# A change to a kernel

A Trainium2 kernel in raw Bass. Each change is traced through the code before it is run; then its result is given, and at the end why.

## The inputs

From the reference program:

~~~python
D_MODEL = 1024
BATCH = 1
SEQ = 256
DEPTH = 1
EPS = 1e-6
NEG_INF = -1e30
FORCE_BONUS = 1e4
NSA_HEADS = 8
NSA_KV_GROUPS = 2
NSA_HPG = NSA_HEADS // NSA_KV_GROUPS
NSA_HEAD_DIM = 64
CMP_BLOCK = 32
CMP_STRIDE = 16
CMP_HIDDEN = 128
SEL_BLOCK = 64
SEL_TOPK = 16
N_LOCAL_FORCED = 2
WINDOW = 512
SEL_Q_CHUNK = 64
Q_BLOCK = 128
MLA_HEADS = 8
MLA_Q_LORA = 256
MLA_KV_LORA = 128
MLA_NOPE_DIM = 64
MLA_ROPE_DIM = 32
MLA_V_DIM = 64
ROPE_THETA = 10000.0
PEER_HEADS = 8
PEER_N_KEYS = 128
PEER_N_EXPERTS = PEER_N_KEYS * PEER_N_KEYS
PEER_QUERY_DIM = 256
PEER_TOPK = 16
PEER_TOKEN_CHUNK = 256
NSA_Q_W = NSA_HEADS * NSA_HEAD_DIM
NSA_KV_W = NSA_KV_GROUPS * NSA_HEAD_DIM
NSA_GATE_W = 3 * NSA_HEADS
MLA_OUT_W = MLA_HEADS * MLA_V_DIM
IN_SPLITS = (NSA_Q_W, NSA_KV_W, NSA_KV_W, NSA_KV_W, NSA_KV_W, NSA_KV_W, NSA_KV_W, NSA_GATE_W,
             MLA_Q_LORA, MLA_KV_LORA, MLA_ROPE_DIM, D_MODEL, D_MODEL)
IN_WIDTH = sum(IN_SPLITS)
~~~

The reference program's inputs, by name, type and shape:

~~~text
x: float32 [1, 256, 1024]
positions: int32 [1, 256]
norm1_g: float32 [1, 1024]
w_in: float32 [1, 1024, 3768]
nsa_cmp_pos_k: float32 [1, 32, 64]
nsa_cmp_w1_k: float32 [1, 2048, 128]
nsa_cmp_w2_k: float32 [1, 128, 64]
nsa_cmp_pos_v: float32 [1, 32, 64]
nsa_cmp_w1_v: float32 [1, 2048, 128]
nsa_cmp_w2_v: float32 [1, 128, 64]
mla_q_norm_g: float32 [1, 256]
mla_kv_norm_g: float32 [1, 128]
mla_w_uq: float32 [1, 256, 768]
mla_w_ukv: float32 [1, 128, 1024]
w_branch_nsa: float32 [1, 512, 1024]
w_branch_mla: float32 [1, 512, 1024]
w_out: float32 [1, 1024, 1024]
norm2_g: float32 [1, 1024]
peer_w_query: float32 [1, 1024, 2048]
peer_sub_keys_1: float32 [1, 128, 128]
peer_sub_keys_2: float32 [1, 128, 128]
peer_expert_down: float32 [1, 16384, 1024]
peer_expert_up: float32 [1, 16384, 1024]
norm_f_g: float32 [1024]
~~~

## The kernel

This version passes the check below. Parts that the changes do not touch are left out, as marked.

~~~python
from contextlib import ExitStack
import numpy as np
import concourse.bass as bass
from concourse import mybir
F32 = mybir.dt.float32
U32 = mybir.dt.uint32
I32 = mybir.dt.int32
ALU = mybir.AluOpType
ACT = mybir.ActivationFunctionType
AXX = mybir.AxisListType.X
P = 128
DM = 1024
TOK = 256
NT = TOK // P
KC = DM // P
HD = 64
NH = 8
NCMP = TOK // 16
ROPE = 32
QKW = HD + ROPE
NK = 128
TOP = 16
EPS = 1e-6
NEG = -1e30
LOWEST = -3e38
GELU_C = 0.044715
GELU_S = float(np.sqrt(2.0 / np.pi))
RING = 8
SLOTS = TOP
STEPS = 2 * NH
LAST = STEPS - 1
DIAGS = SLOTS
LAG = 5
ADDED = (1, 3, 5, 7, 9)
HALVED = (11, 12, 13, 14, 15)
WEIGHED = [k for k in range(SLOTS) if k not in ADDED + HALVED]
TAIL = STEPS * SLOTS - SLOTS - LAG
C_KCMP, C_VCMP, C_KSEL, C_VSEL, C_KWIN, C_VWIN, C_GATE, C_CQ, C_GN = (
    512, 640, 768, 896, 1024, 1152, 1280, 1304, 1720)
MLA_W = 416
CHUNKS = [(C_CQ, MLA_W), (C_KCMP, 512), (C_KWIN, 280), (0, 512)] + [(C_GN + 512 * c, 512) for c in range(4)]
CHUNK_UNITS = (2, 7, 10, 14)
class Steps:
    def __init__(self, eng, sem):
        self.eng, self.sem, self.n, self.turn = eng, sem, 0, 0
    def link(self, ins):
        ins.then_inc(self.sem, 1)
        self.n += 1
        self.eng.wait_ge(self.sem, self.turn + self.n)
    def mark(self, ins):
        ins.then_inc(self.sem, 1)
        self.n += 1
    def wait(self):
        self.eng.wait_ge(self.sem, self.turn + self.n)
def bc(ap, dims):
    return bass.AP(ap.tensor, ap.offset, [list(ap.ap[0])] + [list(d) for d in dims])
def up_place(n):
    if n < TAIL:
        return False, n % RING, n // RING + 1
    i = n - TAIL
    turn, i = i // (2 * RING), i % (2 * RING)
    if i % 2:
        return True, i // 2, STEPS * SLOTS // RING + 1 + turn
    slot = (TAIL + i // 2) % RING
    return False, slot, (TAIL + i // 2) // RING + 1 + turn
def block_program(nc, a, out):
    ctx = ExitStack()
    with ctx:
        def sb(name, words, dt=F32):
            return ctx.enter_context(nc.sbuf_tensor(name, [P, words], dt))
        def sem(name):
            return ctx.enter_context(nc.semaphore(name))
        region_q = sb("region_q", 16384)
        region_w = sb("region_w", 16384)
# ... lines 75 to 87 left out
        banks = [ctx.enter_context(nc.psum_tensor(f"bank{i}", [P, 512], F32)) for i in range(4)]
        xn_ps = ctx.enter_context(nc.psum_tensor("xn_ps", [P, DM], F32))
        banks += [xn_ps[:, 0:512], xn_ps[:, 512:DM]]
        banks += [ctx.enter_context(nc.psum_tensor(f"bank{i}", [P, 512], F32)) for i in (6, 7)]
        def view(t, at, *dims):
            n = int(np.prod(dims))
            v = t[:, at:at + n]
            if len(dims) == 2:
                return v.rearrange("p (a b) -> p a b", a=dims[0])
            if len(dims) == 3:
                return v.rearrange("p (a b c) -> p a b c", a=dims[0], b=dims[1])
            return v
# ... lines 100 to 107 left out
        def chunk(c):
            return win[c % 2][:, 0:8 * CHUNKS[c][1]].rearrange("p (k n) -> p k n", k=KC)
        at = [8192]
        def in_q(*dims):
            v = view(region_q, at[0], *dims)
            at[0] += int(np.prod(dims))
            return v
# ... lines 115 to 127 left out
        def in_w(*dims):
            v = view(region_w, at[0], *dims)
            at[0] += int(np.prod(dims))
            return v
# ... lines 132 to 155 left out
        ring_dn = [gates[:, 0:1024], gates[:, 1024:2048], dn_spare[:, :], view(pool_bd, 5376, 1024)]
# ... lines 157 to 159 left out
        def in_b(*dims):
            v = view(pool_bd, at[0], *dims)
            at[0] += int(np.prod(dims))
            return v
# ... lines 164 to 168 left out
        VBD = in_b(512)
# ... lines 170 to 190 left out
        ab_f = in_b(2, TOP)
        r12 = in_b(2, TOP)
        soft, cof = (in_b(STEPS * TOP) for _ in range(2))
        hdn, dots = in_b(TOP), in_b(TOP)
        gel = in_b(3, TOP)
        diag = in_b(DIAGS, P)
        d_stat = in_b(16)
        assert at[0] <= 5376
        top_i = sb("top_i", 32, U32)
        pos_i = sb("pos_i", 16, U32)
        ab_i = sb("ab_i", 32, U32)
        chosen = sb("chosen", STEPS * TOP, U32)
        pos_i32 = sb("pos_i32", 2, I32)
        x_in = [sem(f"x_in{t}") for t in range(2)]
        win_in = [sem(f"win_in{b}") for b in range(2)]
        win_q_in = sem("win_q_in")
        win0_in = [sem(f"win0_in{k}") for k in range(KC)]
        win1_in = [sem(f"win1_in{h}") for h in range(2)]
        ones_ready = sem("ones_ready")
        gain_in, gain_mm, gain_held = sem("gain_in"), sem("gain_mm"), sem("gain_held")
        vec_in, mla_w_in, mla_w_packed, cmp_w_in, sk_sem, pos_in = (sem(n) for n in (
            "vec_in", "mla_w_in", "mla_w_packed", "cmp_w_in", "sk_sem", "pos_in"))
        wbn_in, wbm_in, wo_in, wq_in, gf_in = (sem(n) for n in ("wbn_in", "wbm_in", "wo_in", "wq_in", "gf_in"))
        wq01_in = sem("wq01_in")
        kk_in, wo_late_in = sem("kk_in"), sem("wo_late_in")
# ... lines 216 to 250 left out
        dn_in = [sem(f"dn_in{r}") for r in range(RING)]
        up_in = [sem(f"up_in{r}") for r in range(RING)]
# ... lines 253 to 258 left out
        GROUPS = [("sel", 0), ("win", 0), ("sel", 1), ("win", 1), ("mla", 0), ("mla", 1)]
        UNITS = [(kind, t, j) for kind, t in GROUPS for j in range(4)]
        def turned(n):
            group, j = n // 4, n % 4
            if UNITS[n][1] == 0:
                return PT_sb[(0, 1, None, None, 0, None)[group]], j
            return PT_sb[{2: (2, 0), 3: (1, 2), 5: (1, 0)}[group][j // 2]], j % 2
        def turned_after(n):
            group, pair = n // 4, n % 4 // 2
            return (0, 0, (0, 1)[pair], (2, 3)[pair], 3, (4, 5)[pair])[group]
        def out_bank(t):
            return banks[4 + t]
        def heads(kind, j):
            return (2 * j, 2 * j + 1) if kind == "mla" else (j, 4 + j)
        HALVES = (slice(0, HD), slice(HD, P))
        PARTS = 7
        FACTORS = 4
        GATE_MM = 4 * PARTS * FACTORS
        GATE_FOLD, GATE_HID, GATE_CMP, GATE_PRE = 8, 22, 40, 44
        def gate_upto(n):
            return min(GATE_MM, GATE_PRE + (GATE_MM - GATE_PRE) * (n + 1) // (len(UNITS) + 1))
        def x_part(t, kh):
            return xTv[:, 4 * kh:4 * kh + 4, t * P:(t + 1) * P]
        def w_part(c, kh, nh):
            return chunk(4 + c)[:, 4 * kh:4 * kh + 4, 256 * nh:256 * nh + 256]
        def gate_part(c, t, nh):
            return gt[:, t, 512 * c + 256 * nh:512 * c + 256 * nh + 256]
        def product(q):
            return banks[6 + q % 2][:, 0:256]
        def view_trig_in(v):
            return v[:, 3:5, :].rearrange("p c (t f) -> p c t f", t=2)
        def xt_bank(t, half):
            return ((2, 3), (0, 1))[t][half]
        def mg_bank(t, half):
            return ((4, 5), (0, 1))[t][half]
        def xt2_bank(t, half):
            return ((4, 5), (2, 3))[t][half]
        def wo_bank(t, half):
            return 2 + half
        def y_bank(t, n):
            return ((0, 1, 6, 7), (0, 1, 2, 3))[t][n]
        def tile_of(s):
            return s // NH
        def of_step(table, s, ranks=slice(0, TOP)):
            return table[:, bass.ds(s * TOP + ranks.start, ranks.stop - ranks.start)]
        def of_slot(table, s, k):
            return table[:, bass.ds(s * TOP + k, 1)]
        def expert_bank(s, half):
            return 2 * tile_of(s) + half
        w_in = a["w_in"]
        tok_rows = [slice(t * P, (t + 1) * P) for t in range(2)]
        def mla_gate(t, half):
            return gt[:, t, DM + half * 512:DM + (half + 1) * 512]
        xn1 = gt[:, 1, 0:DM]
        raw = [gt[:, t, 0:DM].rearrange("p (k n) -> p k n", k=KC) for t in range(2)]
        def out1(half):
            return gt[:, 1, DM + half * 512:DM + (half + 1) * 512]
        first_qT = [banks[6][:, 0:P], banks[7][:, 256:256 + P]]
        RSTD, GELU_C2, GELU_S1, HALF = 18, 36, 38, 40
        def per_token(what, t):
            return stat[:, bass.ds(what + t, 1)]
        cols = [slice(half * 512, (half + 1) * 512) for half in range(2)]
        def up_row(n, at=slice(0, DM)):
            low, slot, _ = up_place(n)
            return ring_dn[slot][:, at] if low else ring_up[:, slot, at]
        def up_landed(n):
            low, slot, count = up_place(n)
            return (dn_in if low else up_in)[slot], 16 * count
        block = ctx.enter_context(nc.Block())
        @block.sync
        def _(sp):
            def load_chunk(c):
                c0, n = CHUNKS[c]
                if c == 0:
                    for k in range(KC):
                        sp.dma_start(chunk(0)[:, k, :], w_in[k * P:(k + 1) * P, c0:c0 + n]).then_inc(win0_in[k], 16)
                    return
                if c == 1:
                    for half in range(2):
                        sp.dma_start(chunk(1)[:, :, 256 * half:256 * (half + 1)],
                                     w_in[:, c0 + 256 * half:c0 + 256 * (half + 1)].rearrange("(k p) n -> p k n", p=P)).then_inc(win1_in[half], 16)
                    return
                if c < 6:
                    sp.wait_ge(a_mm, CHUNK_UNITS[c - 2])
                else:
                    sp.wait_ge(g_mm, PARTS * (c - 5))
                if c != 3:
# ... lines 346 to 407 left out
        def _(pool):
# ... lines 409 to 412 left out
            def rstd(dst, src, n):
                own.link(pool.tensor_scalar(out=dst, in0=src, scalar1=1.0 / n, scalar2=EPS, op0=ALU.mult, op1=ALU.add))
                return pool.tensor_tensor(out=dst, in0=dst, in1=stat[:, 63:64], op=ALU.pow)
# ... lines 416 to 437 left out
            for h in range(NH - 1, -1, -1):
# ... lines 439 to 443 left out
                if h == 3:
                    for t in range(2):
                        for part, width in enumerate((256, 128)):
                            pool.wait_ge(ssq_mla, 2 * t + part + 1)
                            rstd(stat[:, 8 + 2 * t + part:9 + 2 * t + part], stat[:, 4 + 2 * t + part:5 + 2 * t + part], width).then_inc(rstd_mla, 1)
            pool.memset(qm, 0.0)
            pool.memset(km, 0.0).then_inc(clear, 1)
# ... lines 451 to 468 left out
            def add(out_, in0, in1, op=ALU.add):
                for k in range(4):
                    last = pool.tensor_tensor(out=out_[:, k, :], in0=in0[:, k, :], in1=in1[:, k, :], op=op)
                return last
# ... lines 473 to 494 left out
            def rstd_h(t):
                pool.wait_ge(ssq2, 2 * t + 2)
                own.link(pool.tensor_tensor(out=stat[:, 16 + t:17 + t], in0=stat[:, 32 + 2 * t:33 + 2 * t],
                                            in1=stat[:, 33 + 2 * t:34 + 2 * t], op=ALU.add))
                of_h = per_token(RSTD, t)
                own.link(rstd(of_h, stat[:, 16 + t:17 + t], DM))
                pool.tensor_scalar(out=per_token(GELU_C2, t), in0=of_h, scalar1=of_h, scalar2=GELU_C, op0=ALU.mult, op1=ALU.mult).then_inc(rstd2, 1)
                pool.tensor_scalar(out=per_token(GELU_S1, t), in0=of_h, scalar1=GELU_S, scalar2=None, op0=ALU.mult).then_inc(rstd2, 1)
                pool.tensor_scalar(out=per_token(HALF, t), in0=of_h, scalar1=0.5, scalar2=None, op0=ALU.mult).then_inc(rstd2, 1)
            rstd_h(0)
            def gather(row, arrived, table, k, s):
                pool.indirect_dma_start(
                    out=row, out_offset=None, in_=table,
                    in_offset=bass.IndirectOffsetOnAxis(ap=of_slot(chosen, s, k), axis=0)).then_inc(arrived, 16)
            def down(n):
                s, k = n // SLOTS, n % SLOTS
                if n == 0:
                    pool.wait_ge(best_ready, 1)
                elif n == 1:
                    pool.wait_ge(chosen_ready, 1)
                elif 0 < s < 2 and k % 8 == 0 or n == 8:
                    pool.wait_ge(chosen_ready, n // 8 + 1)
                elif k == 0:
                    pool.wait_ge(chosen_ready, s + 3)
                if n >= RING:
                    pool.wait_ge(dn_used, n - RING + 1)
                gather(ring_dn[k % RING], dn_in[k % RING], a["expert_down"], k, s)
            def up(n):
                s, k = n // SLOTS, n % SLOTS
                low, slot, turn = up_place(n)
                if n >= TAIL + 2 * RING:
                    pool.wait_ge(up_used, n - 2 * RING + 1)
                elif low:
                    pool.wait_ge(dn_used, (STEPS - 1) * SLOTS + RING + slot + 1)
                elif n >= TAIL:
                    pool.wait_ge(up_used, TAIL - RING + (n - TAIL) // 2 + 1)
                elif n >= RING:
                    pool.wait_ge(up_used, n - RING + 1)
                gather(up_row(n), up_landed(n)[0], a["expert_up"], k, s)
            for n in range(13):
                if n == RING // 2:
                    pool.wait_ge(y_mm, 6)
                down(n)
# ... lines 538 to 542 left out
            pool.wait_ge(wo_half, 1)
            for n in range(4, RING):
                up(n)
                down(14 + n)
            for n in range(22, 24):
                down(n)
            done = 16 + RING
            for n in range(RING, STEPS * SLOTS):
                if n == 4 * SLOTS:
                    rstd_h(1)
                if n == LAST * SLOTS:
                    pool.wait_ge(ssq3, 1)
                    rstd(stat[:, 26:27], stat[:, 24:25], DM).then_inc(rstd3, 1)
                up(n)
                for _ in range(2):
                    if done <= n + SLOTS + LAG and done < STEPS * SLOTS:
                        down(done)
                        done += 1
        @block.scalar
        def _(act):
            own = Steps(act, own_act)
            def copy(out_, in_, scale=1.0):
                return act.activation(out_, in_, ACT.Copy, scale=scale)
# ... lines 566 to 578 left out
            def a_unit(u, dst, cols=None, scale=1.0):
                act.wait_ge(a_mm, u + 1)
                w = cols or dst.shape[-1]
                return copy(dst, banks[6 + u % 2][:, 0:w], scale)
# ... lines 583 to 606 left out
            def by_rows(dst, b, n, scale=1.0):
                pairs = banks[b][:, :].rearrange("p (a b) -> p a b", a=2)
                for e, rows in enumerate(HALVES):
                    last = copy(dst[rows, 2 * n:2 * n + 2, e, :], pairs[rows], scale)
                last.then_inc(j_act, 1)
# ... lines 612 to 628 left out
            def gate_copy(c):
                act.wait_ge(g_mm, PARTS * c + 1)
                copy(gate_part(c, 1, 1), product(PARTS * c)).then_inc(g_act, 1)
            def gate_tanh(c):
                for t in (1, 0):
                    act.wait_ge(g_dve, 6 * c + 6 - t)
                    block_ = gt[:, t, 512 * c:512 * (c + 1)]
                    act.activation(block_, block_, ACT.Tanh, scale=0.5).then_inc(gate_ready, 1)
# ... lines 637 to 648 left out
            def turned_copy(n):
                w = 2 * (UNITS[n][1] + 1) * P
                to, place = turned(n)
                act.wait_ge(pt_mm, n + 1)
                if turned_after(n) > 0:
                    act.wait_ge(pv_mm, turned_after(n))
                copy(to[:, place * w:(place + 1) * w], banks[2 + n % 2][:, 0:w]).then_inc(pt_cp, 1)
            def outputT_copy(b):
                t, part = b % 2, b // 2
                act.wait_ge(pv_mm, (2, 4, 5, 6)[b])
                copy(oTv[:, 4 * part:4 * part + 4, tok_rows[t]], out_bank(t)[:, :].rearrange("p (a b) -> p a b", a=4)).then_inc(ot_cp, 1)
            N = len(UNITS)
            read, rest = PARTS + 1, 1
            for n, (kind, t, j) in enumerate(UNITS):
                if n >= 2:
                    act.wait_ge(pt_mm, n - 1)
                K = (t + 1) * P
# ... lines 666 to 687 left out
            def mergedT_copy(t):
                for half in range(2):
                    act.wait_ge(mg_mm, 2 * t + half + 1)
                    copy(xTv[:, 4 * half:4 * half + 4, tok_rows[t]],
                         banks[mg_bank(t, half)][:, :].rearrange("p (a b) -> p a b", a=4), 0.5).then_inc(mg_cp, 1)
            def square_h(t):
                for half in range(2):
                    act.wait_ge(h_ready, 2 * t + half + 1)
                    at_sum = 32 + 2 * t + half
                    act.activation(mla_gate(t, half), xs[:, t, cols[half]], ACT.Square, accum_out=stat[:, at_sum:at_sum + 1]).then_inc(ssq2, 1)
            def scaledT_copy(t):
                act.wait_ge(gain_held, 1)
                for half in range(2):
                    act.wait_ge(xt2_mm, 2 * t + half + 1)
                    for k in range(4):
                        last = copy(oTv[:, 4 * half + k, tok_rows[t]], banks[xt2_bank(t, half)][:, k * P:(k + 1) * P],
                                    g2c[:, 4 * half + k:4 * half + k + 1])
                    last.then_inc(xt2_cp, 1)
            def back_copy():
                for half in range(2):
                    act.wait_ge(back_mm, half + 1)
                    own.mark(copy(xn1[:, cols[half]], banks[xt2_bank(1, half)][:, :]))
            def fill_xn1():
                own.wait()
                act.wait_ge(dn_used, NH * SLOTS)
                for half in range(2):
                    copy(xn_ps[:, cols[half]], xn1[:, cols[half]]).then_inc(xn_in, 1)
            def first_query_copy():
                act.wait_ge(q_mm, 1)
                copy(q_T[:, 0:P], first_qT[0]).then_inc(qt_cp, 1)
            def query_copy(p):
                act.wait_ge(q_mm, p + 2)
                copy(q_tok, banks[6][:, 0:256]).then_inc(q_cp, 1)
            def queryT_copy(p):
                act.wait_ge(qt_mm, p)
                copy(q_T, banks[6][:, 256:512]).then_inc(qt_cp, 1)
            def softmax_exp(p):
                act.wait_ge(top_ready, p + 1)
                act.activation(of_step(soft, p), ts_v, ACT.Exp, bias=d_stat[:, 0:1], scale=per_token(RSTD, tile_of(p)),
                               accum_out=d_stat[:, 1:2]).then_inc(exp_ready, 1)
            def gelu_tanh(s):
                act.wait_ge(poly_ready, s + 1)
                act.activation(gel[:, 1, :], gel[:, 0, :], ACT.Tanh, scale=per_token(GELU_S1, tile_of(s))).then_inc(tanh_ready, 1)
            def diagonal(k, s):
                if k == 0:
                    act.wait_ge(cof_ready, s + 1)
                if s > 0:
                    act.wait_ge(up_used, (s - 1) * SLOTS + k + 1)
                act.activation(diag[:, k, :], ident[:, :], ACT.Copy, scale=of_slot(cof, s, k)).then_inc(diag_ready, 1)
            mergedT_copy(0)
            square_h(0)
# ... lines 739 to 786 left out
        def _(dve):
            own = Steps(dve, own_dve)
            link = own.link
            def rawT_copy(t, half):
                dve.wait_ge(xt_mm, 2 * t + half + 1)
                dve.tensor_tensor(out=raw[t][:, 4 * half:4 * half + 4, :],
                                  in0=banks[xt_bank(t, half)][:, :].rearrange("p (a b) -> p a b", a=4),
                                  in1=bc(g1c[:, 4 * half:4 * half + 1], [[1, 4], [0, P]]), op=ALU.mult).then_inc(xr_cp, 1)
            def normedT(t, half):
                if half == 0:
                    dve.wait_ge(rt_mm, t + 1)
                    dve.wait_ge(xr_cp, 2 * t + 2)
                dve.tensor_tensor(out=xTv[:, 4 * half:4 * half + 4, tok_rows[t]], in0=raw[t][:, 4 * half:4 * half + 4, :],
                                  in1=bc(banks[4 + t][:, 0:1], [[0, 4], [1, P]]), op=ALU.mult).then_inc(xt_cp, 1)
            def square_x(t):
                dve.wait_ge(x_in[t], 16)
                dve.tensor_tensor_reduce(out=gt[:, t, DM:DM + 512], in0=xs[:, t, 0:512], in1=xs[:, t, 0:512], scale=1.0 / DM, scalar=0.0,
                                         op0=ALU.mult, op1=ALU.add, accum_out=stat[:, t:t + 1]).then_inc(ssq[t], 1)
# ... lines 805 to 823 left out
            dve.wait_ge(id_ready, 1)
            dve.tensor_reduce(out=fold, in_=ident[:, :].rearrange("p (j n) -> p n j", j=4), axis=AXX, op=ALU.add).then_inc(fold_ready, 1)
            dve.wait_ge(pos_in, 16)
            dve.wait_ge(const_ready, 1)
# ... lines 828 to 957 left out
            def weighed(n):
                kind, t, j = UNITS[n]
                K = (t + 1) * P
# ... lines 961 to 973 left out
            N = len(UNITS)
            read = PARTS + 2
            for n in range(N + 3):
# ... lines 977 to 979 left out
                if n < N:
                    kind, t, j = UNITS[n]
                    K = (t + 1) * P
# ... lines 983 to 992 left out
            def gated(t, n):
                dve.wait_ge(y_mm, 4 * t + n + 1)
                part = gt[:, t, n * 512:(n + 1) * 512]
                dve.scalar_tensor_tensor(out=part, in0=part, scalar=1.0, in1=banks[y_bank(t, n)][:, :], op0=ALU.add,
                                         op1=ALU.mult).then_inc(y_used, 1)
            def merge(t, half):
                dve.wait_ge(y_used, 4 * t + half + 3)
                part = gt[:, t, cols[half]]
                dve.tensor_tensor(out=part, in0=part, in1=mla_gate(t, half), op=ALU.add).then_inc(merged, 1)
            def residual(t, half):
                if half == 0:
                    dve.wait_ge(x_back[t], 16)
                dve.wait_ge(wo_mm, 2 * t + half + 1)
                part = xs[:, t, cols[half]]
                dve.tensor_tensor(out=part, in0=part, in1=banks[wo_bank(t, half)][:, :], op=ALU.add).then_inc(h_ready, 1)
            def scaledT_copy(half):
                dve.wait_ge(xt2_mm, half + 1)
                dve.tensor_tensor(out=oTv[:, 4 * half:4 * half + 4, tok_rows[0]],
                                  in0=banks[xt2_bank(0, half)][:, :].rearrange("p (a b) -> p a b", a=4),
                                  in1=bc(g2c[:, 4 * half:4 * half + 1], [[1, 4], [0, P]]), op=ALU.mult).then_inc(xt2_cp, 1)
# ... lines 1013 to 1020 left out
            def top16(*searches):
                for values, index, src, scratch in searches:
                    own.mark(dve.max(values[:, 0:8], src))
                own.wait()
                yield
                for values, index, src, scratch in searches:
                    own.mark(dve.match_replace(scratch, values[:, 0:8], src, LOWEST))
                for values, index, src, scratch in searches:
                    own.mark(dve.max_index(index[:, 0:8], values[:, 0:8], src))
                own.wait()
                yield
                for values, index, src, scratch in searches:
                    own.mark(dve.max(values[:, 8:16], scratch))
                own.wait()
                yield
                for values, index, src, scratch in searches:
                    own.mark(dve.max_index(index[:, 8:16], values[:, 8:16], scratch))
                own.wait()
                yield
            def highest(p, t):
                dve.wait_ge(rstd2, 3 + 3 * t)
                dve.tensor_scalar(out=d_stat[:, 0:1], in0=ts_v[:, 0:1], scalar1=-1.0, scalar2=per_token(RSTD, t),
                                  op0=ALU.mult, op1=ALU.mult).then_inc(top_ready, 1)
            def decode(p, ranks, shift):
                n = 1 << shift
                ab3 = [v.rearrange("p (a b) -> p a b", a=2)[:, :, ranks] for v in (ab_i[:, :], ab_f.rearrange("p a b -> p (a b)"))]
                own.mark(dve.tensor_scalar(out=ab_i[:, ranks], in0=pos_i[:, ranks], scalar1=shift, scalar2=None, op0=ALU.logical_shift_right))
                own.mark(dve.tensor_scalar(out=ab_i[:, TOP + ranks.start:TOP + ranks.stop], in0=pos_i[:, ranks], scalar1=n - 1, scalar2=None,
                                           op0=ALU.bitwise_and))
                yield
                own.wait()
                own.mark(dve.tensor_copy(ab3[1], ab3[0]))
                yield
                own.wait()
                hot4 = hot[:, 0:2 * 8 * n].rearrange("p (h a b) -> p h a b", h=2, a=8)
                own.mark(dve.tensor_tensor(out=hot4, in0=bc(ab_f[:, 0, ranks.start:ranks.start + 1], [[TOP, 2], [1, 8], [0, n]]),
                                           in1=bc(io16[:, 0:1], [[0, 2], [0, 8], [1, n]]), op=ALU.is_equal))
                yield
                own.wait()
                own.mark(dve.tensor_tensor(out=hot4, in0=hot4, in1=bc(top_if[:, 0, 0:1], [[TOP, 2], [0, 8], [1, n]]), op=ALU.mult))
                yield
                own.wait()
                own.mark(dve.tensor_reduce(out=r12[:, :, ranks], in_=hot4, axis=AXX, op=ALU.add))
                yield
                own.wait()
                if p == 0:
                    ranks = slice(max(ranks.start, 1), ranks.stop)
                dve.scalar_tensor_tensor(out=of_step(chosen, p, ranks), in0=r12[:, 0, ranks], scalar=float(NK), in1=r12[:, 1, ranks],
                                         op0=ALU.mult, op1=ALU.add).then_inc(chosen_ready, 1)
                yield
            def choose_by_eight(p):
                best, rest = slice(0, 8), slice(8, 16)
                keys = [banks[7][:, half * NK:(half + 1) * NK] for half in range(2)]
                left = [scrap[:, half * NK:(half + 1) * NK] for half in range(2)]
                index = [top_i[:, half * TOP:(half + 1) * TOP] for half in range(2)]
                top_i3 = top_i[:, :].rearrange("p (a b) -> p a b", a=2)
                dve.wait_ge(key_mm, p + 1)
                for half in range(2):
                    own.mark(dve.max(top_v[:, half, best], keys[half]))
                yield
                own.wait()
                few = cand[:, 0:64]
                own.mark(dve.tensor_tensor(out=few.rearrange("p (a b) -> p a b", a=8), in0=bc(top_v[:, 0, 0:1], [[1, 8], [0, 8]]),
                                           in1=bc(top_v[:, 1, 0:1], [[0, 8], [1, 8]]), op=ALU.add))
                for half in range(2):
                    own.mark(dve.max_index(index[half][:, best], top_v[:, half, best], keys[half]))
                yield
                own.wait()
                if p > 0:
                    dve.wait_ge(exp_ready, p)
                own.mark(dve.tensor_copy(top_if[:, :, best], top_i3[:, :, best]))
                own.mark(dve.max(ts_v[:, best], few))
                yield
                own.wait()
                own.mark(dve.max_index(pos_i[:, best], ts_v[:, best], few))
                if p == 0:
                    dve.scalar_tensor_tensor(out=chosen[:, 0:1], in0=top_if[:, 0, 0:1], scalar=float(NK), in1=top_if[:, 1, 0:1],
                                             op0=ALU.mult, op1=ALU.add).then_inc(best_ready, 1)
                yield
                own.wait()
                yield from decode(p, best, 3)
                for half in range(2):
                    own.mark(dve.match_replace(left[half], top_v[:, half, best], keys[half], LOWEST))
                yield
                own.wait()
                for half in range(2):
                    own.mark(dve.max(top_v[:, half, rest], left[half]))
                yield
                own.wait()
                for half in range(2):
                    own.mark(dve.max_index(index[half][:, rest], top_v[:, half, rest], left[half]))
                own.mark(dve.tensor_tensor(out=cand.rearrange("p (a b) -> p a b", a=TOP), in0=bc(top_v[:, 0, 0:1], [[1, TOP], [0, TOP]]),
                                           in1=bc(top_v[:, 1, 0:1], [[0, TOP], [1, TOP]]), op=ALU.add))
                yield
                own.wait()
                dve.tensor_copy(top_if[:, :, rest], top_i3[:, :, rest]).then_inc(keys_read, 1)
                own.mark(dve.match_replace(scrap2, ts_v[:, best], cand, LOWEST))
                yield
                own.wait()
                own.mark(dve.max(ts_v[:, rest], scrap2))
                yield
                own.wait()
                highest(p, 0)
                own.mark(dve.max_index(pos_i[:, rest], ts_v[:, rest], scrap2))
                yield
                own.wait()
                dve.wait_ge(keys_read, p + 1)
                yield from decode(p, rest, 4)
            def choose(p, t):
                dve.wait_ge(key_mm, p + 1)
                yield
                yield from top16(*[(top_v[:, half, :], top_i[:, half * TOP:(half + 1) * TOP],
                                    banks[7][:, half * NK:(half + 1) * NK], scrap[:, half * NK:(half + 1) * NK])
                                   for half in range(2)])
                dve.tensor_copy(top_if.rearrange("p a b -> p (a b)"), top_i[:, :]).then_inc(keys_read, 1)
                own.mark(dve.tensor_tensor(out=cand.rearrange("p (a b) -> p a b", a=TOP), in0=bc(top_v[:, 0, 0:1], [[1, TOP], [0, TOP]]),
                                           in1=bc(top_v[:, 1, 0:1], [[0, TOP], [1, TOP]]), op=ALU.add))
                own.wait()
                dve.wait_ge(exp_ready, p)
                yield
# ... lines 1141 to 1143 left out
                own.mark(dve.tensor_scalar(out=ab_i[:, TOP:2 * TOP], in0=pos_i[:, :], scalar1=15, scalar2=None, op0=ALU.bitwise_and))
                own.wait()
                yield
                own.mark(dve.tensor_copy(ab_f.rearrange("p a b -> p (a b)"), ab_i[:, :]))
                own.wait()
                yield
                hot4 = hot.rearrange("p (h a b) -> p h a b", h=2, a=TOP)
                own.mark(dve.tensor_tensor(out=hot4, in0=bc(ab_f[:, 0, 0:1], [[TOP, 2], [1, TOP], [0, TOP]]),
                                           in1=bc(io16[:, 0:1], [[0, 2], [0, TOP], [1, TOP]]), op=ALU.is_equal))
                own.wait()
                dve.wait_ge(keys_read, p + 1)
                yield
                own.mark(dve.tensor_tensor(out=hot4, in0=hot4, in1=bc(top_if[:, 0, 0:1], [[TOP, 2], [0, TOP], [1, TOP]]), op=ALU.mult))
                own.wait()
                yield
                own.mark(dve.tensor_reduce(out=r12.rearrange("p h a -> p (h a)"), in_=hot.rearrange("p (q b) -> p q b", b=TOP), axis=AXX, op=ALU.add))
                own.wait()
                yield
                dve.scalar_tensor_tensor(out=of_step(chosen, p), in0=r12[:, 0, :], scalar=float(NK), in1=r12[:, 1, :],
                                         op0=ALU.mult, op1=ALU.add).then_inc(chosen_ready, 1)
                yield
            AHEAD = 7
            OWN_TURN = 27
            def softmax(p, t):
                dve.wait_ge(exp_ready, p + 1)
                link(dve.reciprocal(d_stat[:, 2:3], d_stat[:, 1:2]))
                own.mark(dve.tensor_scalar(out=of_step(soft, p), in0=of_step(soft, p), scalar1=d_stat[:, 2:3],
                                           scalar2=per_token(HALF, t), op0=ALU.mult, op1=ALU.mult))
            def dot(k, s):
                dve.wait_ge(dn_in[k % RING], (2 * s + k // RING + 1) * 16)
                row = ring_dn[k % RING]
                dve.tensor_tensor_reduce(out=row, in0=xn_ps[:, :], in1=row, scale=1.0, scalar=0.0,
                                         op0=ALU.mult, op1=ALU.add, accum_out=hdn[:, k:k + 1]).then_inc(dn_used, 1)
            def polynomial(s, t):
                dve.wait_ge(dn_used, (s + 1) * SLOTS)
                link(dve.tensor_copy(dots, hdn))
                link(dve.scalar_tensor_tensor(out=gel[:, 0, :], in0=dots, scalar=per_token(GELU_C2, t), in1=dots, op0=ALU.mult, op1=ALU.mult))
                dve.scalar_tensor_tensor(out=gel[:, 0, :], in0=gel[:, 0, :], scalar=1.0, in1=dots, op0=ALU.add, op1=ALU.mult).then_inc(poly_ready, 1)
            def coefficients(s):
                dve.wait_ge(tanh_ready, s + 1)
                link(dve.scalar_tensor_tensor(out=gel[:, 2, :], in0=gel[:, 1, :], scalar=1.0, in1=dots, op0=ALU.add, op1=ALU.mult))
                dve.tensor_tensor(out=of_step(cof, s), in0=gel[:, 2, :], in1=of_step(soft, s), op=ALU.mult).then_inc(cof_ready, 1)
            def add_y(t, half):
                part = xs[:, t, cols[half]]
                return dve.tensor_tensor(out=part, in0=part, in1=banks[2 * t + half][:, :], op=ALU.add)
            def add_row(k, at=slice(0, DM)):
                arrived, count = up_landed(LAST * SLOTS + k)
                dve.wait_ge(arrived, count)
                return dve.scalar_tensor_tensor(out=xs[:, 1, at], in0=up_row(LAST * SLOTS + k, at), scalar=of_slot(cof, LAST, k),
                                                in1=xs[:, 1, at], op0=ALU.mult, op1=ALU.add)
            def norm_f(t, at=slice(0, DM)):
                dve.scalar_tensor_tensor(out=xs[:, t, at], in0=xs[:, t, at], scalar=stat[:, 26 + t:27 + t], in1=gfb[:, at],
                                         op0=ALU.mult, op1=ALU.mult).then_inc(out_ready, 1)
# ... lines 1197 to 1204 left out
            for s in range(2):
                for k in range(SLOTS):
                    dot(k, s)
                    if s == 1 and k == 0:
                        coefficients(0)
                        softmax(1, 0)
# ... lines 1211 to 1213 left out
                        next(picking)
                    if s == 0 and k in (3, 5):
                        half = (k - 3) // 2
                        gated(1, 2 + half)
# ... lines 1218 to 1233 left out
            def begin(s, t, picking=()):
                for k in range(SLOTS - AHEAD):
                    dot(k, s)
                    if k == 0:
                        coefficients(s - 1)
                        softmax(s, t)
                    next(picking, None)
            def turn(s):
                picking = choose(s + 2, (s + 2) >> 3)
                next(picking)
                for k in range(SLOTS - AHEAD, SLOTS):
                    dot(k, s)
                    next(picking, None)
                polynomial(s, s >> 3)
                dve.wait_ge(xn_in, 2 + 2 * ((s + 1) >> 3))
                begin(s + 1, (s + 1) >> 3, picking)
# ... lines 1250 to 1258 left out
            own.mark(add_y(0, 1))
            own.wait()
            dve.engine_nop().then_inc(hy_ready, 1)
            for k in range(SLOTS - AHEAD, SLOTS):
# ... lines 1263 to 1271 left out
            norm_f(0)
            dve.wait_ge(cof_ready, LAST + 1)
            for k in ADDED[:-1]:
                link(add_row(k))
            add_row(ADDED[-1]).then_inc(added, 1)
            dve.wait_ge(added, 1)
            for k in HALVED:
                link(add_row(k, cols[1]))
                if k == HALVED[0]:
                    dve.wait_ge(up_used, LAST * SLOTS + len(WEIGHED))
                    link(add_y(1, 1))
            dve.tensor_tensor_reduce(out=gt[:, 1, cols[1]], in0=xs[:, 1, cols[1]], in1=xs[:, 1, cols[1]], scale=1.0 / DM, scalar=EPS,
# ... lines 1284 to 1292 left out
        def _(pe):
            idn = ident[:, :]
            ones = skT[:, P:2 * P]
            def mm(out_, lhsT, rhs, start=True, stop=True):
                return pe.matmul(out_, lhsT, rhs, start=start, stop=stop)
            def tr(out_, in_):
                return pe.transpose(out_, in_, idn)
            pe.wait_ge(ones_ready, 1)
            def running(n):
                for _ in range(n):
                    mm(banks[6][:, 0:P], ones, ones)
            def rawT(t, half):
                pe.wait_ge(x_in[t], 16)
                for k in range(4):
                    last = tr(banks[xt_bank(t, half)][:, k * P:(k + 1) * P], xs[:, t, (4 * half + k) * P:(4 * half + k + 1) * P])
                last.then_inc(xt_mm, 1)
            def rstdT(t):
                pe.wait_ge(rstd1, t + 1)
                tr(banks[4 + t][:, 0:P], bc(stat[:, 2 + t:3 + t], [[0, P]])).then_inc(rt_mm, 1)
# ... lines 1312 to 1320 left out
            def a_bank():
                u = unit[0]
                if u >= 2:
                    pe.wait_ge(a_cp, u - 1)
                unit[0] += 1
                return banks[6 + u % 2]
            def transposed(w, rows):
                b = a_bank()
                for k in range(KC):
                    last = mm(b[:, 0:TOK], rows(w[:, k, :]), xTv[:, k, :], k == 0, k == KC - 1)
                return last.then_inc(a_mm, 1)
            def by_token(w, t, c0, n):
                b = a_bank()
                for k in range(KC):
                    last = mm(b[:, 0:n], xTv[:, k, tok_rows[t]], w[:, k, c0:c0 + n], k == 0, k == KC - 1)
                return last.then_inc(a_mm, 1)
            def arrived(c):
                pe.wait_ge(win_in[c % 2], 16 * (c // 2 - c % 2))
            gate_done = [0]
            def gate_step(upto):
                while gate_done[0] < upto:
                    q, k = gate_done[0] // FACTORS, gate_done[0] % FACTORS
                    c, i = q // PARTS, q % PARTS
                    if k == 0:
# ... lines 1345 to 1354 left out
                        else:
                            pe.wait_ge(g_dve, 6 * c + (i - 2 if i > 1 else i - 1))
                    left = (x_part(0, 0), x_part(0, 1), xsum2, x_part(1, 0), xsum1, x_part(1, 1), xsum4)[i]
                    right = (w_part(c, 0, 0), w_part(c, 1, 0), wsum2, w_part(c, 0, 1), wsum1, w_part(c, 1, 0), w_part(c, 1, 1))[i]
# ... lines 1359 to 1422 left out
            for t, b in enumerate((1, 4)):
                pe.wait_ge(roped, 2 if t else 1)
                if t == 0:
                    pe.wait_ge(j_act, 2)
# ... lines 1427 to 1470 left out
            def scores(n):
                kind, t, j = UNITS[n]
                K = (t + 1) * P
# ... lines 1474 to 1484 left out
            def turn(n):
                t = UNITS[n][1]
                pe.wait_ge(p_weighed, n + 1)
                if n >= 2:
                    pe.wait_ge(pt_cp, n - 1)
                elif n == 1:
                    pe.wait_ge(ptc_cp, 2)
                for e in range(2):
                    for c in range(t + 1):
                        at_ = (e * (t + 1) + c) * P
                        last = tr(banks[2 + n % 2][:, at_:at_ + P], P_sb[n % 2][:, e, c * P:(c + 1) * P])
                last.then_inc(pt_mm, 1)
# ... lines 1497 to 1515 left out
            def branch_part(t, n, ks):
                part, half = n // 2, n % 2
                for k in ks:
                    last = mm(banks[y_bank(t, n)][:, :], oTv[:, 4 * part + k, tok_rows[t]],
                              (wbn, wbm)[part][:, k, half * 512:(half + 1) * 512], k == 0, k == 3)
                if 3 in ks:
                    last.then_inc(y_mm, 1)
            def branch(t, n):
                pe.wait_ge(ot_cp, 2 * (n // 2) + t + 1)
                branch_part(t, n, range(4))
            N = len(UNITS)
# ... lines 1527 to 1559 left out
            def w_out_part(t, half, ks):
                pe.wait_ge(mg_cp, 2 * t + max(ks) // 4 + 1)
                for k in ks:
                    last = mm(banks[wo_bank(t, half)][:, :], xTv[:, k, tok_rows[t]], wo[:, k, half * 512:(half + 1) * 512], k == 0, k == KC - 1)
                if KC - 1 in ks:
                    last.then_inc(wo_mm, 1)
                elif t == 1 and half == 1:
                    last.then_inc(wo_half, 1)
            def hiddenT(t, half):
                pe.wait_ge(h_ready, 2 * t + half + 1)
                for k in range(4):
                    last = tr(banks[xt2_bank(t, half)][:, k * P:(k + 1) * P], xs[:, t, (4 * half + k) * P:(4 * half + k + 1) * P])
                last.then_inc(xt2_mm, 1)
            def back(t, signal):
                pe.wait_ge(xt2_cp, 2 * t + 2)
                for half in range(2):
                    for k in range(4):
                        last = tr(banks[xt2_bank(t, half)][:, k * P:(k + 1) * P], oTv[:, 4 * half + k, tok_rows[t]])
                    last.then_inc(signal, 1)
            def first_query(d, half):
                pe.wait_ge(xt2_cp, half + 1)
                for k in range(4 * half, 4 * half + 4):
                    last = mm(first_qT[d], wq[:, k, d * P:(d + 1) * P], oTv[:, k, tok_rows[0]], k == 0, k == KC - 1)
                if half == 1:
                    last.then_inc(q_mm, 1)
            def query(p):
                t, head = tile_of(p), p % NH
                if p == 1:
                    pe.wait_ge(qt_cp, 1)
                else:
                    pe.wait_ge(q_cp, p - 1)
                for k in range(KC):
                    last = mm(banks[6][:, 0:256], oTv[:, k, tok_rows[t]], wq[:, k, head * 256:(head + 1) * 256], k == 0, k == KC - 1)
                last.then_inc(q_mm, 1)
            def queryT(p):
                pe.wait_ge(q_cp, p)
                pe.wait_ge(qt_cp, p)
                for half in range(2):
                    last = tr(banks[6][:, 256 + half * P:256 + (half + 1) * P], q_tok[:, half * P:(half + 1) * P])
                last.then_inc(qt_mm, 1)
            def key_scores(p):
                pe.wait_ge(qt_cp, p + 1)
                if not isinstance(p, int) or p > 0:
                    pe.wait_ge(keys_read, p)
                for half in range(2):
                    last = mm(banks[7][:, half * P:(half + 1) * P], q_T[:, half * P:(half + 1) * P], skT[:, half * P:(half + 1) * P])
                last.then_inc(key_mm, 1)
            def weigh(k, s, start=False, stop=(), nth=None):
                pe.wait_ge(diag_ready, s * SLOTS + (k if nth is None else nth) + 1)
                n = s * SLOTS + k
                arrived, count = up_landed(n)
                pe.wait_ge(arrived, count)
                for half in range(2):
                    last = mm(banks[expert_bank(s, half)][:, :], diag[:, k, :], up_row(n, cols[half]), start, half in stop)
                last.then_inc(up_used, 1)
            def weigh_half(k, nth, stop):
                pe.wait_ge(diag_ready, LAST * SLOTS + nth + 1)
                n = LAST * SLOTS + k
                arrived, count = up_landed(n)
                pe.wait_ge(arrived, count)
                return mm(banks[expert_bank(LAST, 0)][:, :], diag[:, k, :], up_row(n, cols[0]), False, stop)
            pe.wait_ge(wbm_in, 16)
# ... lines 1622 to 1662 left out
            def weigh_turn(t, k, s):
                pe.wait_ge(diag_ready, s * SLOTS + k + 1)
                pe.wait_ge(up_in[k % RING], (2 * s + k // RING + 1) * 16)
                for half in range(2):
                    last = mm(banks[2 * t + half][:, :], diag[:, k, :], ring_up[:, k % RING, cols[half]], False, False)
                last.then_inc(up_used, 1)
            def query_turn(t, head, p):
                pe.wait_ge(xt2_cp, 2 * t + 2)
                pe.wait_ge(q_cp, p - 1)
                for k in range(KC):
                    last = mm(banks[6][:, 0:256], oTv[:, k, tok_rows[t]], wq[:, k, bass.ds(head * 256, 256)], k == 0, k == KC - 1)
                last.then_inc(q_mm, 1)
            def step_turn(t, s, ask=None, ahead=0):
                for n in range(SLOTS):
                    k = (n + ahead) % SLOTS
                    at_step = s - 1 if n + ahead < 0 else s + 1 if n + ahead >= SLOTS else s
                    weigh_turn(t, k, at_step)
                    if ask is not None:
                        if k == 5:
                            query_turn(ask, s + 4 - NH * ask, s + 4)
                        if k == 6:
                            queryT(s + 4)
                        if k == 12:
                            key_scores(s + 4)
# ... lines 1687 to 1729 left out
_NAMES = {"w_in": "w_in", "norm1_g": "norm1_g", "pos_k": "nsa_cmp_pos_k", "w1k": "nsa_cmp_w1_k", "w2k": "nsa_cmp_w2_k",
# ... lines 1731 to 1735 left out
def kernel(**inputs):
# ... lines 1737 to 1740 left out
    for short, name in _NAMES.items():
# ... lines 1742 to 1745 left out
        args[short] = nc.dram_tensor(f"in_{short}", v.shape, mybir.dt.from_np(v.dtype), kind="ExternalInput").ap()
    out = nc.dram_tensor("out", (TOK, DM), F32, kind="ExternalOutput").ap()
# ... lines 1748 to 1751 left out
~~~

## The check

Each version is built for the chip and then run in the instruction-level simulator with its race detector on. The run must end, and the outputs must be finite and agree with the reference within bounds. A version can fail by a data race, a semaphore race, a deadlock, NaN or inf, wrong values, a read of memory that it has not written, or a refusal by the build. The simulator fills memory that was never written with NaN and refuses most reads of bytes that still belong to an earlier tile. The race detector takes semaphore waits and drains, with what follows from them, as order. Queue order serves between TensorE's matmuls and transposes, except in the row-tile case below; on another engine it does not order a compute instruction's write after an earlier compute instruction's read, whatever the distance. It also counts as data races, when nothing orders them, two engines on one PSUM bank and 32-partition quadrant, reads included; two matmuls from different row tiles of one tiling mode into one bank and quadrant; and two Pool instructions in which different Q7 cores both read or both write the same 16 partitions, the cores being counted from each operand's start partition. A wait on an engine's compute instruction covers its earlier compute instructions. Most reads of SBUF or PSUM bytes last written under another tensor's name are refused, padding included.

## Change 1, to the kernel above

~~~diff
--- before.py
+++ after.py
@@ -35,6 +35,11 @@
 HALVED = (11, 12, 13, 14, 15)
 WEIGHED = [k for k in range(SLOTS) if k not in ADDED + HALVED]
 TAIL = STEPS * SLOTS - SLOTS - LAG
+APART = RING - 1
+BEHIND = 6
+LOW_KEYS = 96
+LOW_ROWS = LOW_KEYS * NK
+BEYOND = 65536.0
 C_KCMP, C_VCMP, C_KSEL, C_VSEL, C_KWIN, C_VWIN, C_GATE, C_CQ, C_GN = (
     512, 640, 768, 896, 1024, 1152, 1280, 1304, 1720)
 MLA_W = 416
@@ -200,6 +205,8 @@
         pos_i = sb("pos_i", 16, U32)
         ab_i = sb("ab_i", 32, U32)
         chosen = sb("chosen", STEPS * TOP, U32)
+        chosen_high = sb("chosen_high", STEPS * 2, U32)
+        high_f = sb("high_f", 4)
         pos_i32 = sb("pos_i32", 2, I32)
         x_in = [sem(f"x_in{t}") for t in range(2)]
         win_in = [sem(f"win_in{b}") for b in range(2)]
@@ -303,6 +310,8 @@
             return table[:, bass.ds(s * TOP + ranks.start, ranks.stop - ranks.start)]
         def of_slot(table, s, k):
             return table[:, bass.ds(s * TOP + k, 1)]
+        def high_of(s, k):
+            return chosen_high[:, bass.ds(s * 2 + k // RING, 1)]
         def expert_bank(s, half):
             return 2 * tile_of(s) + half
         w_in = a["w_in"]
@@ -323,7 +332,7 @@
             return ring_dn[slot][:, at] if low else ring_up[:, slot, at]
         def up_landed(n):
             low, slot, count = up_place(n)
-            return (dn_in if low else up_in)[slot], 16 * count
+            return (dn_in if low else up_in)[slot], 16 * (count + (2 * LAST if low and slot == APART else 0))
         block = ctx.enter_context(nc.Block())
         @block.sync
         def _(sp):
@@ -506,6 +515,11 @@
                 pool.indirect_dma_start(
                     out=row, out_offset=None, in_=table,
                     in_offset=bass.IndirectOffsetOnAxis(ap=of_slot(chosen, s, k), axis=0)).then_inc(arrived, 16)
+            def part(index, bound):
+                pool.indirect_dma_start(
+                    out=ring_dn[APART], out_offset=None, in_=a["expert_down"],
+                    in_offset=bass.IndirectOffsetOnAxis(ap=index, axis=0),
+                    bounds_check=bound, oob_is_err=False).then_inc(dn_in[APART], 16)
             def down(n):
                 s, k = n // SLOTS, n % SLOTS
                 if n == 0:
@@ -518,7 +532,14 @@
                     pool.wait_ge(chosen_ready, s + 3)
                 if n >= RING:
                     pool.wait_ge(dn_used, n - RING + 1)
-                gather(ring_dn[k % RING], dn_in[k % RING], a["expert_down"], k, s)
+                if k % RING != APART or s == LAST:
+                    gather(ring_dn[k % RING], dn_in[k % RING], a["expert_down"], k, s)
+                else:
+                    part(of_slot(chosen, s, k), LOW_ROWS - 1)
+                first = n - BEHIND
+                if 0 <= first < LAST * SLOTS and first % RING == APART:
+                    pool.wait_ge(dn_in[APART], 32 * (first // RING) + 16)
+                    part(high_of(first // SLOTS, first % SLOTS), NK * NK - 1)
             def up(n):
                 s, k = n // SLOTS, n % SLOTS
                 low, slot, turn = up_place(n)
@@ -1041,6 +1062,13 @@
                 dve.wait_ge(rstd2, 3 + 3 * t)
                 dve.tensor_scalar(out=d_stat[:, 0:1], in0=ts_v[:, 0:1], scalar1=-1.0, scalar2=per_token(RSTD, t),
                                   op0=ALU.mult, op1=ALU.mult).then_inc(top_ready, 1)
+            def high(p, k):
+                own.mark(dve.tensor_scalar(out=high_f[:, 0:1], in0=r12[:, 0, k:k + 1], scalar1=float(LOW_KEYS), scalar2=BEYOND,
+                                           op0=ALU.is_lt, op1=ALU.mult))
+                own.mark(dve.scalar_tensor_tensor(out=high_f[:, 1:2], in0=r12[:, 0, k:k + 1], scalar=float(NK), in1=r12[:, 1, k:k + 1],
+                                                  op0=ALU.mult, op1=ALU.add))
+                own.wait()
+                link(dve.tensor_tensor(out=high_of(p, k), in0=high_f[:, 0:1], in1=high_f[:, 1:2], op=ALU.add))
             def decode(p, ranks, shift):
                 n = 1 << shift
                 ab3 = [v.rearrange("p (a b) -> p a b", a=2)[:, :, ranks] for v in (ab_i[:, :], ab_f.rearrange("p a b -> p (a b)"))]
@@ -1063,6 +1091,7 @@
                 own.mark(dve.tensor_reduce(out=r12[:, :, ranks], in_=hot4, axis=AXX, op=ALU.add))
                 yield
                 own.wait()
+                high(p, ranks.stop - 1)
                 if p == 0:
                     ranks = slice(max(ranks.start, 1), ranks.stop)
                 dve.scalar_tensor_tensor(out=of_step(chosen, p, ranks), in0=r12[:, 0, ranks], scalar=float(NK), in1=r12[:, 1, ranks],
@@ -1159,18 +1188,23 @@
                 own.mark(dve.tensor_reduce(out=r12.rearrange("p h a -> p (h a)"), in_=hot.rearrange("p (q b) -> p q b", b=TOP), axis=AXX, op=ALU.add))
                 own.wait()
                 yield
+                for k in (RING - 1, SLOTS - 1):
+                    high(p, k)
                 dve.scalar_tensor_tensor(out=of_step(chosen, p), in0=r12[:, 0, :], scalar=float(NK), in1=r12[:, 1, :],
                                          op0=ALU.mult, op1=ALU.add).then_inc(chosen_ready, 1)
                 yield
             AHEAD = 7
-            OWN_TURN = 27
+            OWN_TURN = 33
             def softmax(p, t):
                 dve.wait_ge(exp_ready, p + 1)
                 link(dve.reciprocal(d_stat[:, 2:3], d_stat[:, 1:2]))
                 own.mark(dve.tensor_scalar(out=of_step(soft, p), in0=of_step(soft, p), scalar1=d_stat[:, 2:3],
                                            scalar2=per_token(HALF, t), op0=ALU.mult, op1=ALU.mult))
             def dot(k, s):
-                dve.wait_ge(dn_in[k % RING], (2 * s + k // RING + 1) * 16)
+                turn_ = 2 * s + k // RING + 1
+                if k % RING == APART:
+                    turn_ = turn_ + 2 * LAST if s is LAST else turn_ * 2
+                dve.wait_ge(dn_in[k % RING], turn_ * 16)
                 row = ring_dn[k % RING]
                 dve.tensor_tensor_reduce(out=row, in0=xn_ps[:, :], in1=row, scale=1.0, scalar=0.0,
                                          op0=ALU.mult, op1=ALU.add, accum_out=hdn[:, k:k + 1]).then_inc(dn_used, 1)
~~~

### Trace

1. Hunks in order.
 - Constants: APART=7, BEHIND=6, LOW_KEYS=96, LOW_ROWS=12288, BEYOND=65536.
 - SBUF: chosen_high (32 U32) and high_f (4 F32), with accessor high_of at column 2s+k//8.
 - up_landed: a low place in slot 7 counts 2*LAST more.
 - Pool: new part(). down() splits each slot-7 gather for s<15 into two DMAs on dn_in[7].
 - DVE: high() is called in decode and choose; OWN_TURN goes 27 to 33; dot() has a new count for slot 7.

2. Does every partition receive exactly one row? The first DMA takes `chosen` with bound 12287. It transfers when r0*128+r1 <= 12287, which is r0 <= 95. The second takes `high_of` with bound 16383. For r0<96 the index has 65536 added and is beyond the bound; for r0>=96 the addend is 0 and the index lies in 12288..16383. The two sets are complementary. With `oob_is_err=False` the skipped rows keep old bytes, and the other DMA overwrites exactly those partitions. The largest value, 77823, is exact in fp32 and fits U32. This closes values and unwritten memory, given that keyword's meaning.

3. Who writes chosen_high before Pool reads it? decode calls `high(p, ranks.stop - 1)` before ranks is narrowed: k=7 goes to column 2p, k=15 to 2p+1. choose calls k=7 and 15. The final write is linked, and the instruction that increments chosen_ready follows. B(7), the second DMA of gather 7, goes out in down(13), after down(1) waited for chosen_ready 1. B(15) goes out in down(21), after down(8) waited for 2. In later steps the half holding the index was waited for by its own down. Closed.

4. Same-engine hazards inside high. Two marks write high_f[0] and high_f[1]; `own.wait()` precedes the add, and `link` waits after it. The second high rewrites high_f only after that link. r12 was waited for by the caller before each call. Operands are [P,1] SBUF columns starting at the same partition; writing fp32 arithmetic to U32 is the form chosen already takes. No operand is illegal.

5. Does OWN_TURN agree?
 - choose: 2+4+2+2=10 for the first search, cand 1, one further search 1+2+1+1=5 (partly in left-out lines), shift and mask 2, copy 1, is_equal 1, mult 1, reduce 1, giving 22.
 - softmax 2, polynomial 2 and coefficients 1 make 27, the old constant.
 - high adds three, called twice: 33. The new constant matches.

6. Counts on dn_in[7]. Gather 7 is j=0: A raises the semaphore to 16, Pool in down(13) waits 32*0+16, B raises it to 32, and dot(7,0) waits (0+0+1)*2*16=32. Gather 15: A to 48, Pool waits 32+16=48, B to 64; dot waits 2*2*16=64. Middle, s=7, k=7, j=14: Pool waits 464, dot waits 15*2*16=480. Last split, n=239, j=29: Pool waits 944 in down(245), dot waits 960. At s=15, k=7: one gather gives 976; turn_=31+30=61, and 61*16=976. k=15 gives 992. up(250) sits at low slot 7, count 33+30=63, so 1008. All agree.

7. Does `s is LAST` pick the right branch? Printed turn(s) chooses s+2, which must stay at or below 15, so the loop's begin(s+1) reaches at most 14. Step 15 is reached with a Python integer, and a small integer has one identity. The lines around the last begin are left out, but a symbolic 15 would have no choose to pair with.

8. Can two DMAs mix their increments? The Trainium skill's DMA page warns that two DMAs in flight on one semaphore may fill each other's count. B is issued only after Pool waited for A's full 16. The next A in slot 7 waits `dn_used >= n-7`, which follows the dot that waited for both. There is never more than one in flight. The same waits order A's write, B's write, the dot's read and in-place write, and the next A. Closed for both kinds of race.

9. Is up_used or up_in touched? weigh_turn waits on up_in only; low places go through up_landed, which both Pool's target and DVE/PE waits share. dn_in in slots other than 7 keeps its count.

10. Does delaying B deadlock the steady loop? B(m) follows down(m+6), which waits dn_used >= m-1; dots through m-2 suffice. down(m+6) comes after up(m-15), which needs up_used >= m-22, meaning weigh(m-23). For m=16s+15 that is step s-1, rank 8; for m=16s+7 it is step s-1, rank 0. Both need coefficients(s-1), issued in begin after dot(0,s), ahead of either dot. For m=16s+15, down(16(s+1)) also needs choose(s+1), which runs 1+7 nexts in turn(s-1) and nine in begin(s), 17 against its 16 yields, so it ends by dot(8,s). No cycle.

11. PE within that: key_scores at rank 12 of step s-2 needs an earlier choice's keys_read. For the printed ask of s+4 this is choose(s+1)'s first search, finished in turn(s-1). That closes the aligned case; `ahead` could shift ranks, and the step_turn calls are left out.

12. Prologue. dot(15,0) now needs down(21), which follows `pool.wait_ge(wo_half, 1)` and needs chosen_ready 3; before, only dot(16) and dot(18) did. wo_half needs merged halves of tile 1; `gated` sits at k=3 and 5, well before 15. chosen_ready 3 is the tenth next of choose_by_eight(1), assuming it is the picking of s=0. The number of nexts per dot is in left-out lines. They also decide whether choose(2) ends before dot(15,1), which B(31) in down(37) now requires; it was needed only before dot(32). With one next per dot started at dot(0,1), the sixteenth next would come just after dot(15,1), so this is a real but unseen risk.

13. For dot(7,0), B(7) is in down(13), within the left-out Pool lines. down(13) itself waits dn_used 6, met by dot(5,0). dot(23) needs down(29), after up(10), which needs weigh(2), available after coefficients(0) at dot(0,1). It also needs chosen_ready 4, again dependent on the unseen pace.

14. Tail: B(239) in down(245) runs at up(224), ahead of the ssq3 wait at n=240. up(250) waits dn_used 256 for the slot's last dot. Space grows by 144 bytes per partition, small.

15. Weighing. Values, counts and races close by numbers, and the constants 33 and 2*LAST come out exact. The riskiest new access is B's write into ring_dn[7] over A's, closed by `pool.wait_ge(dn_in[APART], 32 * (first // RING) + 16)`. The remaining danger is a prologue deadlock around dots 15, 23 and 31, which no printed line establishes. The forecast is a pass, with deadlock as the alternative.

Verdict before the run: it passes the check (chance of passing: 69 in 100).

### Result

The version passed the check. It also gave the right result on a Trainium2 chip.

## Why change 1 passed

A near version failed with a data race:

~~~text
RaceCondition: Single-core race (core 0)
WRITE(region_w) without proper synchronization with prior op WRITE(region_w) that updates dn_in7 to 16, but this WRITE only waited on dn_in7 >= 0. Both are SDMA packets (numbered per (queue, engine) ring, over the whole run, in the order their producers registered them): prior is packets on SWDGE queue 0 (qPoolDynamic) engines 0,1,2,3,4,5,6,7,8,9,10,11,12,13,14,15 (#7 on engine 0); current is packets on SWDGE queue 0 (qPoolDynamic) engines 0,1,2,3,4,5,6,7,8,9,10,11,12,13,14,15 (#8 on engine 0): same ring (engine 0), but no packet from #7 up to (not including) #8 carries DMB or WB, and a bit on [cut]
[cut]
~~~

From that version to this one (the hunks that bear on the fault; 2 others are left out):

~~~diff
--- before.py
+++ after.py
@@ -37,4 +37,5 @@
 TAIL = STEPS * SLOTS - SLOTS - LAG
 APART = RING - 1
+BEHIND = 6
 LOW_KEYS = 96
 LOW_ROWS = LOW_KEYS * NK
@@ -515,4 +516,9 @@
                     out=row, out_offset=None, in_=table,
                     in_offset=bass.IndirectOffsetOnAxis(ap=of_slot(chosen, s, k), axis=0)).then_inc(arrived, 16)
+            def part(index, bound):
+                pool.indirect_dma_start(
+                    out=ring_dn[APART], out_offset=None, in_=a["expert_down"],
+                    in_offset=bass.IndirectOffsetOnAxis(ap=index, axis=0),
+                    bounds_check=bound, oob_is_err=False).then_inc(dn_in[APART], 16)
             def down(n):
                 s, k = n // SLOTS, n % SLOTS
@@ -527,12 +533,12 @@
                 if n >= RING:
                     pool.wait_ge(dn_used, n - RING + 1)
-                if k % RING != APART:
+                if k % RING != APART or s == LAST:
                     gather(ring_dn[k % RING], dn_in[k % RING], a["expert_down"], k, s)
-                    return
-                for index, bound in ((of_slot(chosen, s, k), LOW_ROWS - 1), (high_of(s, k), NK * NK - 1)):
-                    pool.indirect_dma_start(
-                        out=ring_dn[APART], out_offset=None, in_=a["expert_down"],
-                        in_offset=bass.IndirectOffsetOnAxis(ap=index, axis=0),
-                        bounds_check=bound, oob_is_err=False).then_inc(dn_in[APART], 16)
+                else:
+                    part(of_slot(chosen, s, k), LOW_ROWS - 1)
+                first = n - BEHIND
+                if 0 <= first < LAST * SLOTS and first % RING == APART:
+                    pool.wait_ge(dn_in[APART], 32 * (first // RING) + 16)
+                    part(high_of(first // SLOTS, first % SLOTS), NK * NK - 1)
             def up(n):
                 s, k = n // SLOTS, n % SLOTS
~~~

For every split gather, two indirect DMAs write the same tile, `ring_dn[APART]`, and both raise `dn_in[APART]`. The place most easily broken is the second write landing while the first is in flight.

`pool.wait_ge(dn_in[APART], 32 * (first // RING) + 16)` keeps it right. For gather 7 the first DMA takes the semaphore to 16, and down(13) waits for 16 before it issues the second. Gather 239 waits for 944 in down(245).

The near version issued both DMAs back to back in one `for index, bound in (...)` loop. Its message says so: the prior write "updates dn_in7 to 16", the current one "only waited on dn_in7 >= 0". The pair is likely that of gather 7, packets #7 and #8 on the Pool queue.

The deciding rule is in the message and the Trainium skill's DMA page alike: one queue does not order a DMA's write after an earlier DMA's write, while the full completion count does. The bounds send each partition's row through only one of the two DMAs, since rows up to 12287 go to the first and 12288 to 16383 to the second. The detector still reported the two writes. Harm from the near version on a chip is not run.

`BEHIND = 6` keeps the wait before the refill: down(13) precedes down(15), whose `dn_used` wait needs dot(7,0).

The trace in hindsight. The forecast was right. Steps 6 and 8 decided it: 16, 48, 464 and 944 for Pool, and 32, 64, 480 and 960 for the dots, all recount. Step 12 is false in "before, only dot(16) and dot(18) did": those are the earliest dots whose own gathers Pool issues behind its waits for chosen_ready 3 and `wo_half`, and every later dot stands behind them too. The figures 22+5=27, 27+6=33 and 1008 hold. Steps 5, 7, 10, 11, 12 and 13 leaned partly on left-out lines. The pass settles the open doubts of step 12 and 13 about the pace of the choices before dots 15, 23 and 31: no deadlock arose. It also settles the `ahead` doubt of step 11.

To carry over. When one gather is split into two DMAs on the same destination and semaphore, check that the issuing engine waits for the first one's full count before the second, and recount every later wait on that semaphore.
